# A change to a kernel

A Trainium2 kernel in Tile for eight cores. Each change is traced through the code before it is run; then its result is given, and at the end why.

## The inputs

From the reference program:

~~~python
D_MODEL = 1024
BATCH = 1
SEQ = 2048
DEPTH = 1
CTX_LEN = 256
GRID_W = 64
D_INNER = 2 * D_MODEL
W_POOL = D_INNER // 2
W_SSD = D_INNER - W_POOL
POOL_WINDOWS = (2, 4, 8, 16)
N_POOL_GROUPS = len(POOL_WINDOWS)
POOL_GROUP_W = W_POOL // N_POOL_GROUPS
SSD_HEADDIM = 64
SSD_HEADS = W_SSD // SSD_HEADDIM
SSD_GROUPS = 4
SSD_HEADS_PER_GROUP = SSD_HEADS // SSD_GROUPS
D_STATE = 128
D_CONV = 4
CONV_LEFT = D_CONV // 2
CHUNK = 128
N_DIR = 2
GN = SSD_GROUPS * D_STATE
CONV_DIM = W_SSD + 2 * GN
OFF_POOL_Z = W_POOL
OFF_SSD_Z = 2 * W_POOL
OFF_XBC = 2 * W_POOL + W_SSD
OFF_DT = OFF_XBC + CONV_DIM
PROJ_DIM = OFF_DT + N_DIR * SSD_HEADS
EPS = 1e-6
kernel_name = "hybrid_pool_ssd_prefix_dit_block"
_first_inputs = setup_float32
_narrow_inputs = setup_float32
~~~

The reference program's inputs, by name, type and shape, before any split over the cores:

~~~text
x: bfloat16 [1, 2048, 1024]
c: bfloat16 [1, 1024]
ctx: bfloat16 [1, 256, 1024]
c_ctx: bfloat16 [1024]
norm_w: bfloat16 [1, 1024]
w_ada: bfloat16 [1, 1024, 3072]
b_ada: bfloat16 [1, 3072]
w_in: bfloat16 [1, 1024, 5152]
conv_w: bfloat16 [1, 4, 2048]
conv_b: bfloat16 [1, 2048]
a_log: bfloat16 [1, 2, 16]
dt_bias: bfloat16 [1, 2, 16]
d_skip: bfloat16 [1, 16]
ssd_norm_w: bfloat16 [1, 1024]
pool_w: bfloat16 [1, 4, 256, 256]
pool_scale: bfloat16 [1, 1024]
w_out: bfloat16 [1, 2048, 1024]
final_norm_w: bfloat16 [1024]
~~~

## The kernel

This version passes the check below. Parts that the changes do not touch are left out, as marked.

~~~python
import ml_dtypes
import numpy as np
from concourse import bass, mybir
from concourse.libnrt import PhysicalAddress, get_dma_mask_from_physical, logical_to_physical_core_id
BF = mybir.dt.bfloat16
F32 = mybir.dt.float32
AF = mybir.ActivationFunctionType
OP = mybir.AluOpType
G8 = [list(range(8))]
ALL = ("core_a", "core_b", "hbm")
GRP = ("core_a", "core_b")
EPS = 1e-6
def input_shard_spec():
    return {
        "ctx": (None, ALL, None),
        "w_ada": (None, None, ALL),
        "b_ada": (None, ALL),
        "a_log": (None, None, GRP),
        "dt_bias": (None, None, GRP),
        "d_skip": (None, GRP),
        "pool_w": (None, GRP, None, "hbm"),
        "pool_scale": (None, ALL),
    }
def _tables():
    i = np.arange(128)
    ident = np.eye(128)
    uf = (i[:, None] <= i[None, :]).astype(np.float32)
    ub = (i[:, None] >= i[None, :]).astype(np.float32)
    cb = np.concatenate([ident, uf, ub], 1).astype(ml_dtypes.bfloat16)
    cf = np.concatenate([ident, uf, ub], 1).astype(np.float32)
    def box(n, w):
        m = np.zeros((n, n))
        for t in range(n):
            lo, hi = max(t - w // 2, 0), min(t + w - w // 2, n)
            m[lo:hi, t] = 1.0 / (hi - lo)
        return m
# ... lines 37 to 47 left out
def kernel(tc, ins, outs):
    nc = tc.nc
    out = outs[0]
    V, S, P, T = nc.vector, nc.scalar, nc.gpsimd, nc.tensor
    cb_np, cf_np, pool_np, hm_np = _tables()
    cb_d = nc.inline_tensor(cb_np, name="cb_table")
    cf_d = nc.inline_tensor(cf_np, name="cf_table")
    pool_d = nc.inline_tensor(pool_np, name="pool_table")
    half_d = nc.inline_tensor(hm_np, name="half_table")
    pid = nc.partition_id()
# ... lines 58 to 63 left out
    with contextlib.ExitStack() as es:
        big = es.enter_context(tc.tile_pool(name="big", bufs=1))
        sb = es.enter_context(tc.tile_pool(name="sb", bufs=1))
        dr = es.enter_context(tc.tile_pool(name="dr", bufs=1, space=bass.MemoryType.DRAM))
        ps = es.enter_context(tc.tile_pool(name="ps", bufs=1, space=bass.MemoryType.PSUM))
        def mm_ps(name="mm"):
            return ps.tile([128, 512], F32, name=name, tag="mm", bufs=4)
        def tr_ps(name="tr", dt=BF, n=1024):
            return ps.tile([128, n], dt, name=name, tag="tr", bufs=2)
        def sm_ps(name="sm"):
            return ps.tile([128, 512], F32, name=name, tag="sm", bufs=2)
        xc = big.tile([32, 1024], BF, name="xc", offset=130144)
        nc.sync.dma_start(out=xc[:], in_=ins["ctx"][0])
        rows1 = big.tile([27, 128], BF, name="rows1", offset=147552)
        S.dma_start(out=rows1[0:8, :], in_=ins["c"][0].rearrange("(k p) -> k p", p=128))
        S.dma_start(out=rows1[8:16, :], in_=ins["c_ctx"][:].rearrange("(k p) -> k p", p=128))
        S.dma_start(out=rows1[16:24, :], in_=ins["norm_w"][0].rearrange("(k p) -> k p", p=128))
        S.dma_start(out=rows1[24:27, :], in_=ins["b_ada"][0].rearrange("(k p) -> k p", p=128))
        cb = sb.tile([128, 384], BF, name="cb")
        nc.sync.dma_start(out=cb[:], in_=cb_d[:])
        xi = [big.tile([128, 1024], BF, name=f"xi{q}", offset=52800 + 2048 * q) for q in range(2)]
        for q in range(2):
            nc.sync.dma_start(out=xi[q][:], in_=x_in[0, bass.ds(pid * 128 + q * 1024, 128), :])
        wada = big.tile([128, 8, 384], BF, name="wada", offset=124000)
        nc.sync.dma_start(out=wada[:], in_=ins["w_ada"][0].rearrange("(k p) c -> p k c", p=128))
        warm = sb.tile([1, 8], F32, name="warm")
        V.memset(warm[:], 0.0)
        S.activation(warm[:], warm[:], AF.Silu)
        ident = cb[:, 0:128]
        cf = big.tile([128, 384], F32, name="cf", offset=144480)
        wu = big.tile([128, 8, 256], BF, name="wu", offset=115808)
        wraw = big.tile([128, 8, 904], BF, name="wraw", offset=66560)
        dtb_in = sb.tile([1, 8], BF, name="dtb_in")
        nc.sync.dma_start(out=dtb_in[:], in_=ins["dt_bias"][:].rearrange("a d h -> a (d h)"))
        al_in = sb.tile([128, 8], BF, name="al_in")
        nc.sync.dma_start(out=al_in[:], in_=ins["a_log"][:].rearrange("a d h -> (a d h)").partition_broadcast(128))
        dsk_in = sb.tile([128, 4], BF, name="dsk_in")
        nc.sync.dma_start(out=dsk_in[:], in_=ins["d_skip"][0].partition_broadcast(128))
        hmask = sb.tile([128, 2], F32, name="hmask")
        nc.sync.dma_start(out=hmask[:], in_=half_d[bass.ds(half * 128, 128), :])
        nc.sync.dma_start(out=cf[:], in_=cf_d[:])
        w_k = w_in[0].rearrange("(k p) c -> p k c", p=128)
        wdt32 = big.tile([128, 8, 32], BF, name="wdt32", offset=147040)
# ... lines 107 to 110 left out
        rows2 = big.tile([21, 128], BF, name="rows2", offset=147808)
# ... lines 112 to 116 left out
        P.dma_start(out=rows2[8:12, :], in_=cw[:, bass.ds(g * 128 + 1024, 128)])
        P.dma_start(out=rows2[12:16, :], in_=cw[:, bass.ds(g * 128 + 1536, 128)])
# ... lines 119 to 127 left out
        P.dma_start(out=rows2[20:21, :], in_=ins["pool_scale"][:])
        nwr = sb.tile([128, 256], BF, name="nwr")
        P.dma_start(
            out=nwr[:], in_=ins["ssd_norm_w"][0, bass.ds(g * 256, 256)].partition_broadcast(128)
        )
        cbr = sb.tile([128, 256], BF, name="cbr")
        V.memset(cbr[:], 0.0)
        P.dma_start(out=cbr[0:1, :], in_=cbias[bass.ds(g * 256, 256)].rearrange("(j p) -> j p", j=1))
        nc.sync.dma_start(out=wraw[:, :, 648:776], in_=w_k[:, :, bass.ds(g * 128 + 4608, 128)])
        wlin = big.tile([128, 2, 128], BF, name="wlin", offset=146528)
        ptab = sb.tile([128, 384], BF, name="ptab")
        ones_f = big.tile([128, 128], F32, name="ones_f", offset=146016)
        P.memset(ones_f[:], 1.0)
        ones_b = sb.tile([128, 128], BF, name="ones_b")
        P.memset(ones_b[:], 1.0)
        t1 = tr_ps("t1")
        T.transpose(t1[:, 0:27], rows1[:], ident[0:27, 0:27])
        cols1 = sb.tile([128, 27], F32, name="cols1")
        V.tensor_copy(cols1[:], t1[:, 0:27])
        silc = sb.tile([128, 2, 8], BF, name="silc")
# ... lines 148 to 158 left out
        modo = sb.tile([128, 3, 2], F32, name="modo")
# ... lines 160 to 165 left out
        hms = big.tile([128, 9, 8, 132], BF, name="hms", offset=148576)
        hcT = big.tile([128, 8, 32], BF, name="hcT", offset=65088)
        junk = [big.tile([128, 1024], BF, name=f"junk{q}", offset=o) for q, o in ((0, 63040), (1, 140384))]
        xn = [big.tile([128, 1024], BF, name=f"xn{q}", offset=56896 + 2048 * q) for q in range(3)]
        ss = [sb.tile([128, 1], F32, name=f"ss{q}") for q in range(3)]
        rs = [sb.tile([128, 1], F32, name=f"rs{q}") for q in range(3)]
        def rsqrt(dst, x, n=2):
            np_, w = x.shape[0], x.shape[1]
            uid[0] += 1
            hx = sb.tile([128, w], F32, name=f"rq_h{uid[0]}", tag=f"rq_h{w}", bufs=2)
            y = sb.tile([128, w], F32, name=f"rq_y{uid[0]}", tag=f"rq_y{w}", bufs=2)
            t = sb.tile([128, w], F32, name=f"rq_t{uid[0]}", tag=f"rq_t{w}", bufs=2)
# ... lines 178 to 181 left out
            for i in range(n):
# ... lines 183 to 187 left out
                V.scalar_tensor_tensor(dst if i == n - 1 else y, t, 1.5, y, OP.add, OP.mult)
        def norm_rows(src, dst, np_, j):
            if j == 0:
                V.scalar_tensor_tensor(
                    junk[1][0:np_, :], src, 1.0 / 1024.0, src, OP.mult, OP.mult, accum_out=ss[j][0:np_, :]
                )
            else:
                S.activation(junk[0][0:np_, :], src, AF.Square, scale=1.0 / 32.0, accum_out=ss[j][0:np_, :])
            V.tensor_scalar(ss[j][0:np_, :], ss[j][0:np_, :], EPS, None, OP.add)
            rsqrt(rs[j][0:np_, :], ss[j][0:np_, :])
            V.tensor_scalar(dst, src, rs[j][0:np_, :], None, OP.mult)
# ... lines 199 to 224 left out
        modv = sb.tile([128, 24, 2], F32, name="modv")
        hmA = big.tile([128, 8, 8, 132], BF, name="hmA", offset=0)
        hmB = big.tile([128, 8, 8, 132], BF, name="hmB", offset=16896)
        hmc = big.tile([128, 8, 8, 32], BF, name="hmc", offset=132192)
        with tc.collective(
            replica_groups=G8, shared_outs=[modv[:], hmA[:], hmc[:]], sems=3, stream="in"
        ) as cc:
# ... lines 232 to 248 left out
            )
            cc.wait_inc(cc.sems[0], i0, acquire=[modv[:]])
            cc.wait_inc(cc.sems[1], i1, acquire=[hmc[:]])
            cc.wait_inc(cc.sems[2], i2, acquire=[hmA[:]])
        sh_b = sb.tile([128, 8, 2], BF, name="sh_b")
        V.tensor_copy(sh_b[:], modv[:, 0:8, :])
        A = sb.tile([128, 2, 8], F32, name="A")
        for c_ in range(2):
            V.scalar_tensor_tensor(A[:, c_, :], modv[:, 8:16, c_], 1.0, cols1[:, 16:24], OP.add, OP.mult)
        V.tensor_copy(
            wraw[:, :, 0:8].rearrange("p k (d h) -> p k d h", d=2),
            wdt32[:].rearrange("p k (d h) -> p k d h", d=2)[:, :, :, bass.ds(g * 4, 4)],
        )
        wctx = big.tile([128, 8, 384], BF, name="wctx", offset=81024)
        wdtc = big.tile([128, 8, 8], BF, name="wdtc", offset=148064)
        wlat = big.tile([128, 8, 904], BF, name="wlat", offset=101344)
        V.tensor_tensor(
            wdtc[:], wraw[:, :, 0:8], A[:, 1, :].unsqueeze(2).broadcast_to([128, 8, 8]), OP.mult
        )
        for k in range(8):
            S.activation(wctx[:, k, :], wraw[:, k, 264:648], AF.Copy, scale=A[:, 1, k : k + 1])
        S.dma_start(out=wu[:], in_=w_k[:, :, bass.ds(g * 256, 256)])
        S.dma_start(out=wlin[:], in_=ins["pool_w"][0, 0].rearrange("(k p) c -> p k c", p=128))
        S.dma_start(out=wraw[:, :, 776:904], in_=w_k[:, :, bass.ds(pid * 128 + 1024, 128)])
        S.dma_start(out=ptab[:], in_=pool_d[bass.ds(g * 128, 128), :])
        wo = big.tile([128, 16, 1024], BF, name="wo", offset=33792)
        wo_d = ins["w_out"][0].rearrange("(k p) c -> p k c", p=128)
        for j in range(8):
            S.dma_start(out=wo[:, j * 2 : j * 2 + 2, :], in_=wo_d[:, j * 2 : j * 2 + 2, :])
        hmn = big.tile([128, 8, 256], BF, name="hmn", offset=136288)
        V.tensor_copy(hmn[:].rearrange("p k (r t) -> p r k t", r=8), hmc[:])
        for k in range(8):
            V.tensor_scalar(wlat[:, k, 0:264], wraw[:, k, 0:264], A[:, 0, k : k + 1], None, OP.mult)
        for k in range(8):
            V.tensor_scalar(wlat[:, k, 264:776], wraw[:, k, 264:776], A[:, 0, k : k + 1], None, OP.mult)
        bcol_ps = sm_ps("bcol_ps")
        ccols = [264, 392, 520, 648, 776]
        for j, c0 in enumerate(ccols):
            for k in range(8):
                T.matmul(
                    bcol_ps[:, j * 2 : j * 2 + 2],
                    wraw[:, k, c0 : c0 + 128],
                    sh_b[:, k, :],
                    start=(k == 0),
                    stop=(k == 7),
                )
        bcol = sb.tile([128, 5, 2], F32, name="bcol")
        V.tensor_copy(bcol[:], bcol_ps[:, 0:10])
        brow_ps = sm_ps("brow_ps")
        for c0, n, c_, o0 in ((0, 8, 0, 0), (0, 8, 1, 8), (8, 256, 0, 16)):
            for k in range(8):
                T.matmul(
                    brow_ps[0:1, o0 : o0 + n],
                    sh_b[:, k, c_ : c_ + 1],
                    wraw[:, k, c0 : c0 + n],
                    start=(k == 0),
                    stop=(k == 7),
                )
        brow_zs = sb.tile([128, 264], BF, name="brow_zs")
        V.memset(brow_zs[:], 0.0)
        V.tensor_copy(brow_zs[0:1, 8:264], brow_ps[0:1, 16:272])
        dtrow = sb.tile([1, 2, 8], F32, name="dtrow")
        V.tensor_tensor(
            dtrow[:],
            brow_ps[0:1, 0:16].rearrange("p (c m) -> p c m", c=2),
            dtb_in[:].unsqueeze(1).broadcast_to([1, 2, 8]),
            OP.add,
        )
        dtb_ps = sm_ps("dtb_ps")
        T.matmul(dtb_ps[:, 0:16], ones_f[0:1, :], dtrow[:].rearrange("p c m -> p (c m)"), start=True, stop=True)
        dtb = sb.tile([128, 2, 8], F32, name="dtb")
        V.tensor_copy(dtb[:], dtb_ps[:, 0:16])
        hal = sb.tile([128, 8, 4], BF, name="hal")
        P.tensor_copy(hal[:, :, 0:2], hmA[:, 7, :, 128:130])
        P.tensor_copy(hal[:, :, 2:3], hmA[:, 0, :, 130:131])
        t2 = tr_ps("t2")
        T.transpose(t2[:, 0:21], rows2[:], ident[0:21, 0:21])
        cols2 = sb.tile([128, 21], F32, name="cols2")
        V.tensor_copy(cols2[:], t2[:, 0:21])
        diag = big.tile([128, 16, 128], BF, name="diag", offset=97248)
        dcol = [[k * 2 for k in range(4)], [k * 2 + 1 for k in range(4)], [8, 9, 10, 11], [12, 13, 14, 15]]
        for ti in range(4):
            for k in range(4):
                j = dcol[ti][k]
                V.tensor_scalar(diag[:, ti * 4 + k, :], ident, cols2[:, j : j + 1], None, OP.mult)
        cbcol = [cols2[:, 16 + ti : 17 + ti] for ti in range(4)]
        diagd = sb.tile([128, 4, 128], BF, name="diagd")
        dsk = sb.tile([128, 4], F32, name="dsk")
        V.tensor_copy(dsk[:], dsk_in[:])
        for h in range(4):
            V.tensor_scalar(diagd[:, h, :], ident, dsk[:, h : h + 1], None, OP.mult)
        a8 = sb.tile([128, 8], F32, name="a8")
        grow = sb.tile([128, 1024], BF, name="grow")
        for kk in range(2):
            gp = mm_ps("gp")
            for k in range(4):
                dg = big.tile([128, 128], BF, name=f"dg{kk}{k}", offset=142432 + 256 * (k % 2))
                V.tensor_scalar(dg[:], ident, modv[:, 16 + kk * 4 + k, 0:1], None, OP.mult)
                T.matmul(gp[:, k * 128 : k * 128 + 128], ones_b[:], dg[:], start=True, stop=True)
            S.copy(grow[:, kk * 512 : kk * 512 + 512], gp[:])
        uT = [big.tile([128, 1027], BF, name=f"uT{t}", offset=87296 + 2080 * t) for t in range(4)]
        uTc = [big.tile([128, 259], BF, name=f"uTc{t}", offset=95616 + 544 * t) for t in range(3)]
        for t in range(3):
            P.memset(uTc[t][:, 0:2], 0.0)
            P.memset(uTc[t][:, 258:259], 0.0)
            pc = mm_ps("pc")
            for k in range(8):
                T.matmul(
                    pc[:, 0:256],
                    wctx[:, k, t * 128 : t * 128 + 128],
                    hmn[:, k, :],
                    start=(k == 0),
                    stop=(k == 7),
                )
            V.tensor_scalar(uTc[t][:, 2:258], pc[:, 0:256], bcol[:, t, 1:2], None, OP.add)
        dtv = sb.tile([128, 10, 8], F32, name="dtv")
        zs = sb.tile([128, 8, 256], BF, name="zs")
        for i in range(10):
            pz = mm_ps("pz")
            for k in range(8):
                if i < 2:
                    T.matmul(
                        pz[:, 0:8], hmn[:, k, i * 128 : i * 128 + 128], wdtc[:, k, :], start=(k == 0), stop=(k == 7)
                    )
                else:
                    T.matmul(
                        pz[:, 0:264], hmA[:, i - 2, k, 0:128], wlat[:, k, 0:264], start=(k == 0), stop=False
                    )
            if i >= 2:
                T.matmul(pz[:, 0:264], ones_b[:], brow_zs[:], start=False, stop=True)
            V.tensor_tensor(dtv[:, i, :], pz[:, 0:8], dtb[:, 1 if i < 2 else 0, :], OP.add)
            if i >= 2:
                S.activation(zs[:, i - 2, :], pz[:, 8:264], AF.Silu)
        dta = sb.tile([128, 10, 8], F32, name="dta")
        e_ = sb.tile([128, 10, 8], F32, name="e_")
        lg = sb.tile([128, 10, 8], F32, name="lg")
        po = sb.tile([128, 10, 8], F32, name="po")
        mk = sb.tile([128, 10, 8], mybir.dt.uint32, name="mk")
        dt = sb.tile([128, 10, 8], F32, name="dt")
        adt = sb.tile([128, 10, 8], F32, name="adt")
# ... lines 389 to 406 left out
        ac = sb.tile([128, 20, 8], F32, name="ac")
        V.tensor_copy(ac[:], ac_ps[:, 0:160])
        tot = ac[:, 10:20, :]
        dcy = sb.tile([128, 10, 8], F32, name="dcy")
        S.activation(dcy[:], tot, AF.Exp)
        tmp = sb.tile([128, 10, 8], F32, name="tmp")
        wst = sb.tile([128, 10, 8], F32, name="wst")
# ... lines 414 to 417 left out
        tots = sb.tile([128, 8, 8], F32, name="tots")
        V.tensor_copy(tots[:, :, 0:4], tot[:, 9:1:-1, 0:4])
        V.tensor_copy(tots[:, :, 4:8], tot[:, 2:10, 4:8])
        aft = sb.tile([128, 9, 8], F32, name="aft")
# ... lines 422 to 425 left out
        wend = sb.tile([128, 8, 8], F32, name="wend")
        V.tensor_tensor(wend[:, :, 0:4], aft[:, 7::-1, 0:4], wst[:, 2:10, 0:4], OP.mult)
        V.tensor_tensor(wend[:, :, 4:8], aft[:, 0:8, 4:8], wst[:, 2:10, 4:8], OP.mult)
        lnd = sb.tile([128, 8, 8], F32, name="lnd")
        acl = sb.tile([128, 8, 8], F32, name="acl")
        V.tensor_scalar(lnd[:], dt[:, 2:10, :], 1e-38, None, OP.max)
        S.activation(lnd[:], lnd[:], AF.Ln)
        V.tensor_tensor(acl[:], ac[:, 2:10, :], lnd[:], OP.subtract)
        acT_ps = ps.tile([128, 512], F32, name="acT_ps", tag="sm", bufs=2)
        T.transpose(acT_ps[0:64, 0:128], ac[:, 2:10, :].rearrange("p c m -> p (c m)"), cf[:, 0:128])
        acT = sb.tile([64, 128], F32, name="acT")
        V.tensor_copy(acT[:], acT_ps[0:64, 0:128])
        eaT = big.tile([64, 128], BF, name="eaT", offset=148192)
        S.activation(eaT[:], acT[:], AF.Exp)
        ea_d = dr.tile([64, 128], BF, name="ea_d")
        nc.sync.dma_start(out=ea_d[:], in_=eaT[:])
        ac_d = dr.tile([64, 128], F32, name="ac_d")
        nc.sync.dma_start(out=ac_d[:], in_=acT[:])
        for j in range(16):
            V.tensor_tensor(wo[:, j, :], wo[:, j, :], grow[:], OP.mult)
        P.tensor_copy(hms[:, 8, 0, 131:132], wo[:, 15, 0:1])
        with tc.collective(replica_groups=G8, shared_outs=[hmB[:]], sems=1, stream="in2") as cc:
            i3 = cc.remote_dma_broadcast_einops(
                hmB[:].rearrange("p r k t -> p r (k t)"),
# ... lines 450 to 490 left out
        SC = [big.tile([128, 2, 8, 128], BF, name=f"SC{i}", offset=sc_o[i]) for i in range(8)]
        ar_o = [132192, 136288, 140384, 144480, 148576, 87296, 91392, 132192]
        segs = {}
        def decay(i):
            AR = big.tile([128, 8, 128], F32, name=f"AR{i}", offset=ar_o[i])
            nc.sync.dma_start(
                out=AR[:].rearrange("p m l -> p (m l)"),
                in_=ac_d[i * 8 : i * 8 + 8, :].rearrange("m l -> (m l)").partition_broadcast(128),
            )
            nc.sync.dma_start(
                out=SC[i][:, 1].rearrange("p m l -> p (m l)"),
                in_=ea_d[i * 8 : i * 8 + 8, :].rearrange("m l -> (m l)").partition_broadcast(128),
            )
            for m in range(8):
                V.tensor_scalar(
                    AR[:, m, :], AR[:, m, :], acl[:, i, m : m + 1], lnd[:, i, m : m + 1], OP.subtract, OP.min
                )
            segs[i] = AR
        def decay_exp(i):
            S.activation(SC[i][:, 0], segs[i][:], AF.Exp, bias=zc[:])
        for i in range(5):
            decay(i)
        BT = sb.tile([128, 10, 128], BF, name="BT")
        CT = sb.tile([128, 8, 128], BF, name="CT")
        xt = sb.tile([128, 10, 256], BF, name="xt")
        Bt = sb.tile([128, 10, 128], BF, name="Bt")
        def conv_ch(t, src, o, n, dst):
            pv = mm_ps("pv")
            for k in range(4):
                T.matmul(pv[:, 0:n], diag[:, t * 4 + k, :], src[:, o + k : o + k + n], start=(k == 0), stop=(k == 3))
            S.activation(dst, pv[:, 0:n], AF.Silu, bias=cbcol[t])
        def conv_tok(src, o, i):
            pv = mm_ps("pvt")
            for t in range(2):
# ... lines 525 to 548 left out
        for j in range(2):
# ... lines 550 to 552 left out
            V.tensor_copy(Bt[:, j * 5 : j * 5 + 5, :], tb[:, 0:640])
        def weigh(eng, dst, i, w):
            eng.tensor_tensor(
                dst.rearrange("p (d h c) -> p d h c", d=2, h=4),
                xt[:, i, :].rearrange("p (h c) -> p h c", h=4).unsqueeze(1).broadcast_to([128, 2, 4, 64]),
                w.rearrange("p (d h) -> p d h", d=2).unsqueeze(3).broadcast_to([128, 2, 4, 64]),
                OP.mult,
            )
        xw = [
            big.tile([128, 512], BF, name=f"xw{i}", offset=(119904 + 1024 * i if i < 2 else 152672 + 1024 * (i - 2)))
            for i in range(10)
        ]
        for i in range(10):
            weigh(P if i >= 2 else V, xw[i][:], i, wst[:, i, :])
        hctx = sb.tile([128, 512], F32, name="hctx")
        def bcast8(ap):
            return ap.unsqueeze(2).broadcast_to([128, 8, 64])
        def v8(ap):
            return ap.rearrange("p (m c) -> p m c", m=8)
        with tc.high_priority():
            for s_ in range(2):
# ... lines 574 to 578 left out
                else:
                    dcx = sb.tile([128, 8], F32, name="dcx")
# ... lines 581 to 584 left out
            wsel = sb.tile([128, 8, 4], F32, name="wsel")
            asel = sb.tile([128, 4], F32, name="asel")
# ... lines 587 to 589 left out
            for i in range(8):
                xe = big.tile([128, 256], BF, name=f"xe{i}", offset=162912 + 512 * (i % 2))
# ... lines 592 to 598 left out
            htmp = sb.tile([128, 256], F32, name="htmp")
            esel = sb.tile([128, 256], BF, name="esel")
# ... lines 601 to 607 left out
            ercv = big.tile([128, 8, 256], BF, name="ercv", offset=119904)
# ... lines 609 to 613 left out
        for k in range(8):
            V.tensor_scalar(wlat[:, k, 776:904], wraw[:, k, 776:904], A[:, 0, k : k + 1], None, OP.mult)
        zp = sb.tile([128, 2048], BF, name="zp")
        def nat(a, n):
            return half * (2 * n) + n * a if a < 2 else (1 - half) * (2 * n) + n * (a - 2)
        for a in range(4):
            src = hmA if a < 2 else hmB
            pz = mm_ps("pzp")
            for k in range(8):
                T.matmul(
                    pz[:],
                    wlat[:, k, 776:904],
                    src[:, 4 * (a % 2) : 4 * (a % 2) + 4, k, 0:128],
                    start=(k == 0),
# ... lines 628 to 630 left out
        wuT = big.tile([128, 2, 1024], BF, name="wuT", offset=119904)
# ... lines 632 to 638 left out
        wul = big.tile([128, 8, 128], BF, name="wul", offset=160864)
        for kk in range(2):
# ... lines 641 to 656 left out
        vA = big.tile([128, 16, 128], BF, name="vA", offset=115808)
        for b in range(4):
            src, r0 = (hmA if b < 2 else hmB), (b % 2) * 4
            pv = mm_ps("pva")
            for j in range(4):
                for k in range(8):
# ... lines 663 to 668 left out
                    )
            S.copy(vA[:, b * 4 : b * 4 + 4, :], pv[:])
        zc = sb.tile([128, 1], F32, name="zc")
        V.tensor_scalar(zc[:], zp[:, bass.ds(nat(3, 512), 1)], 0.0, 0.0, OP.min, OP.max)
        for i in range(5):
            decay_exp(i)
# ... lines 675 to 677 left out
        def masked(i):
            gps = sm_ps("gps")
            T.matmul(gps[:, 0:128], BT[:, 2 + i, :], CT[:, i, :], start=True, stop=True)
            Gm = big.tile([128, 2, 128], BF, name=f"Gm{i}", offset=163936 + 512 * (i % 2))
            V.tensor_tensor(
                Gm[:],
                gps[:, 0:128].unsqueeze(1).broadcast_to([128, 2, 128]),
                cb[:, 128:384].rearrange("p (d l) -> p d l", d=2),
                OP.mult,
            )
            sv = SC[i][:, 0].rearrange("p (d h) l -> p d h l", d=2)
            V.tensor_tensor(sv, sv, Gm[:].unsqueeze(2).broadcast_to([128, 2, 4, 128]), OP.mult)
            (P if i >= 4 else V).tensor_tensor(
                SC[i][:, 1], SC[i][:, 1], CT[:, i : i + 1, :].broadcast_to([128, 8, 128]), OP.mult
            )
        dcp = sb.tile([128, 8, 8], F32, name="dcp")
        V.tensor_copy(dcp[:, :, 0:4], dcy[:, 2:10, 0:4])
        V.tensor_copy(dcp[:, :, 4:8], dcy[:, 9:1:-1, 4:8])
        hb = big.tile([128, 8, 512], BF, name="hb", offset=144480)
        with tc.high_priority():
            hcur = sb.tile([128, 512], F32, name="hcur0", tag="hcur", bufs=2)
            V.tensor_copy(hcur[:], hctx[:])
            oth = g * 2 + 1 - half
            V.tensor_copy(
                hcur[:].rearrange("p (d c) -> p d c", d=2)[:, bass.ds(1 - half, 1), :],
                ercv[:, bass.ds(oth, 1), :],
            )
            for s_ in range(8):
                P.tensor_copy(hb[:, s_, 0:256], hcur[:, 0:256])
                P.tensor_copy(hb[:, 7 - s_, 256:512], hcur[:, 256:512])
                if s_ == 7:
                    break
                pst = sm_ps("pst")
                T.matmul(pst[:, 0:256], Bt[:, 2 + s_, :], xw[2 + s_][:, 0:256], start=True, stop=True)
                T.matmul(pst[:, 256:512], Bt[:, 9 - s_, :], xw[9 - s_][:, 256:512], start=True, stop=True)
                hnew = sb.tile([128, 512], F32, name=f"hcur{s_ + 1}", tag="hcur", bufs=2)
                V.tensor_tensor(v8(hnew[:]), v8(hcur[:]), bcast8(dcp[:, s_, :]), OP.mult)
                V.tensor_tensor(hnew[:], hnew[:], pst[:], OP.add)
                hcur = hnew
        for i in range(8):
            masked(i)
        rb = big.tile([128, 64, 32], BF, name="rb", offset=0)
        nv = big.tile([128, 64, 32], BF, name="nv", offset=4096)
        tB = big.tile([128, 16, 128], BF, name="tB", offset=8192)
        psnd = big.tile([128, 2, 8, 128], BF, name="psnd", offset=16896)
        prcv = big.tile([128, 2, 8, 128], BF, name="prcv", offset=20992)
        def pool_branch():
            for b in range(4):
                for half_, dst in ((0, rb), (1, nv)):
# ... lines 727 to 782 left out
        xo = [big.tile([128, 1024], BF, name=f"xo{q}", offset=25088 + 2048 * q) for q in range(2)]
# ... lines 784 to 789 left out
        fw = big.tile([128, 1024], BF, name="fw", offset=29184)
        nc.sync.dma_start(out=fw[:], in_=ins["final_norm_w"][:].partition_broadcast(128))
        def ssd_round(q, snd):
            gts = []
            gs = sb.tile([128, 2, 4], F32, name="gs", tag="gs", bufs=2)
            for j in range(4):
                i = q * 4 + j
                py = sm_ps("py")
# ... lines 798 to 807 left out
                gt = big.tile([128, 256], BF, name=f"gt{i}", offset=31232 + 512 * j)
                V.tensor_tensor(gt[:], py[:, 0:256], zs[:, i, :], OP.mult)
                jg = big.tile([128, 256], BF, name=f"jg{i}", offset=33280)
# ... lines 811 to 814 left out
            for j in range(4):
# ... lines 816 to 823 left out
                )
        def out_pool(q):
            po_ = [mm_ps("po") for _ in range(2)]
            for n in range(2):
                T.matmul(po_[n][:], ident, xo[q][:, n * 512 : n * 512 + 512], start=True, stop=False)
                for r in range(8):
                    T.matmul(po_[n][:], prcv[:, q, r, :], wo[:, r, n * 512 : n * 512 + 512], start=False, stop=False)
            return po_
        def finish(q, rcv, po_):
            jk = big.tile([128, 1024], BF, name=f"jk{q}", offset=140384)
            ot = big.tile([128, 1024], BF, name=f"ot{q}", offset=(142432, 138336)[q])
# ... lines 835 to 845 left out
            fs = sb.tile([128, 2], F32, name=f"fs{q}")
            fr = sb.tile([128, 2], F32, name=f"fr{q}")
# ... lines 848 to 862 left out
            og = big.tile([128, 8, 1024], BF, name=f"og{q}", offset=(66560, 144480)[q])
# ... lines 864 to 893 left out
        for q in range(2):
            snd = big.tile([128, 2, 8, 64], BF, name=f"snd{q}", offset=12288 + 2048 * q)
            rcv = big.tile([128, 2, 8, 64], BF, name=f"rcv{q}", offset=160864 + 2048 * q)
# ... lines 897 to 906 left out
~~~

## The check

Each version is built for the chip and then run in the instruction-level simulator with its race detector on. The run must end, and the outputs must be finite and agree with the reference within bounds. A version can fail by a data race, a semaphore race, a deadlock, NaN or inf, wrong values, a read of memory that it has not written, or a refusal by the build. The simulator fills memory that was never written with NaN and refuses most reads of bytes that still belong to an earlier tile. Tile gives a tile its slot at its first write; tiles of one tag take their slots in the order in which the code first writes them, while other ready work may be reordered; a deadlock over slots is found when the kernel is built. The race detector takes semaphore waits and drains, with what follows from them, as order. Queue order serves between TensorE's matmuls and transposes, except in the row-tile case below; on another engine it does not order a compute instruction's write after an earlier compute instruction's read, whatever the distance. It also counts as data races, when nothing orders them, two engines on one PSUM bank and 32-partition quadrant, reads included; two matmuls from different row tiles of one tiling mode into one bank and quadrant; and two Pool instructions in which different Q7 cores both read or both write the same 16 partitions, the cores being counted from each operand's start partition. A wait on an engine's compute instruction covers its earlier compute instructions. Most reads of SBUF or PSUM bytes last written under another tensor's name are refused, padding included.

## Change 1, to the kernel above

~~~diff
--- before.py
+++ after.py
@@ -74,13 +74,13 @@
             return ps.tile([128, 512], F32, name=name, tag="sm", bufs=2)
         xc = big.tile([32, 1024], BF, name="xc", offset=130144)
         nc.sync.dma_start(out=xc[:], in_=ins["ctx"][0])
+        cb = sb.tile([128, 384], BF, name="cb")
+        S.dma_start(out=cb[:], in_=cb_d[:])
         rows1 = big.tile([27, 128], BF, name="rows1", offset=147552)
         S.dma_start(out=rows1[0:8, :], in_=ins["c"][0].rearrange("(k p) -> k p", p=128))
         S.dma_start(out=rows1[8:16, :], in_=ins["c_ctx"][:].rearrange("(k p) -> k p", p=128))
         S.dma_start(out=rows1[16:24, :], in_=ins["norm_w"][0].rearrange("(k p) -> k p", p=128))
         S.dma_start(out=rows1[24:27, :], in_=ins["b_ada"][0].rearrange("(k p) -> k p", p=128))
-        cb = sb.tile([128, 384], BF, name="cb")
-        nc.sync.dma_start(out=cb[:], in_=cb_d[:])
         xi = [big.tile([128, 1024], BF, name=f"xi{q}", offset=52800 + 2048 * q) for q in range(2)]
         for q in range(2):
             nc.sync.dma_start(out=xi[q][:], in_=x_in[0, bass.ds(pid * 128 + q * 1024, 128), :])
@@ -134,7 +134,7 @@
         V.memset(cbr[:], 0.0)
         P.dma_start(out=cbr[0:1, :], in_=cbias[bass.ds(g * 256, 256)].rearrange("(j p) -> j p", j=1))
         nc.sync.dma_start(out=wraw[:, :, 648:776], in_=w_k[:, :, bass.ds(g * 128 + 4608, 128)])
-        wlin = big.tile([128, 2, 128], BF, name="wlin", offset=146528)
+        wlin = sb.tile([128, 2, 128], BF, name="wlin")
         ptab = sb.tile([128, 384], BF, name="ptab")
         ones_f = big.tile([128, 128], F32, name="ones_f", offset=146016)
         P.memset(ones_f[:], 1.0)
@@ -250,74 +250,127 @@
             cc.wait_inc(cc.sems[0], i0, acquire=[modv[:]])
             cc.wait_inc(cc.sems[1], i1, acquire=[hmc[:]])
             cc.wait_inc(cc.sems[2], i2, acquire=[hmA[:]])
-        sh_b = sb.tile([128, 8, 2], BF, name="sh_b")
-        V.tensor_copy(sh_b[:], modv[:, 0:8, :])
-        A = sb.tile([128, 2, 8], F32, name="A")
-        for c_ in range(2):
-            V.scalar_tensor_tensor(A[:, c_, :], modv[:, 8:16, c_], 1.0, cols1[:, 16:24], OP.add, OP.mult)
-        V.tensor_copy(
-            wraw[:, :, 0:8].rearrange("p k (d h) -> p k d h", d=2),
-            wdt32[:].rearrange("p k (d h) -> p k d h", d=2)[:, :, :, bass.ds(g * 4, 4)],
-        )
-        wctx = big.tile([128, 8, 384], BF, name="wctx", offset=81024)
-        wdtc = big.tile([128, 8, 8], BF, name="wdtc", offset=148064)
-        wlat = big.tile([128, 8, 904], BF, name="wlat", offset=101344)
-        V.tensor_tensor(
-            wdtc[:], wraw[:, :, 0:8], A[:, 1, :].unsqueeze(2).broadcast_to([128, 8, 8]), OP.mult
-        )
-        for k in range(8):
-            S.activation(wctx[:, k, :], wraw[:, k, 264:648], AF.Copy, scale=A[:, 1, k : k + 1])
-        S.dma_start(out=wu[:], in_=w_k[:, :, bass.ds(g * 256, 256)])
-        S.dma_start(out=wlin[:], in_=ins["pool_w"][0, 0].rearrange("(k p) c -> p k c", p=128))
-        S.dma_start(out=wraw[:, :, 776:904], in_=w_k[:, :, bass.ds(pid * 128 + 1024, 128)])
-        S.dma_start(out=ptab[:], in_=pool_d[bass.ds(g * 128, 128), :])
+        P.tensor_copy(wu[:, 0, 0:1], hms[:, 8, 0, 130:131])
+        nc.sync.dma_start(out=wu[:], in_=w_k[:, :, bass.ds(g * 256, 256)])
+        nc.sync.dma_start(out=wlin[:], in_=ins["pool_w"][0, 0].rearrange("(k p) c -> p k c", p=128))
+        nc.sync.dma_start(out=wraw[:, :, 776:904], in_=w_k[:, :, bass.ds(pid * 128 + 1024, 128)])
+        nc.sync.dma_start(out=ptab[:], in_=pool_d[bass.ds(g * 128, 128), :])
         wo = big.tile([128, 16, 1024], BF, name="wo", offset=33792)
         wo_d = ins["w_out"][0].rearrange("(k p) c -> p k c", p=128)
         for j in range(8):
-            S.dma_start(out=wo[:, j * 2 : j * 2 + 2, :], in_=wo_d[:, j * 2 : j * 2 + 2, :])
-        hmn = big.tile([128, 8, 256], BF, name="hmn", offset=136288)
-        V.tensor_copy(hmn[:].rearrange("p k (r t) -> p r k t", r=8), hmc[:])
-        for k in range(8):
-            V.tensor_scalar(wlat[:, k, 0:264], wraw[:, k, 0:264], A[:, 0, k : k + 1], None, OP.mult)
-        for k in range(8):
-            V.tensor_scalar(wlat[:, k, 264:776], wraw[:, k, 264:776], A[:, 0, k : k + 1], None, OP.mult)
-        bcol_ps = sm_ps("bcol_ps")
-        ccols = [264, 392, 520, 648, 776]
-        for j, c0 in enumerate(ccols):
+            nc.sync.dma_start(out=wo[:, j * 2 : j * 2 + 2, :], in_=wo_d[:, j * 2 : j * 2 + 2, :])
+        with tc.manual_schedule(engines={mybir.EngineType.DVE, mybir.EngineType.PE}):
+            sh_b = sb.tile([128, 8, 2], BF, name="sh_b")
+            V.tensor_copy(sh_b[:], modv[:, 0:8, :])
+            A = sb.tile([128, 2, 8], F32, name="A")
+            for c_ in range(2):
+                V.scalar_tensor_tensor(A[:, c_, :], modv[:, 8:16, c_], 1.0, cols1[:, 16:24], OP.add, OP.mult)
+            wctx = big.tile([128, 8, 384], BF, name="wctx", offset=81024)
+            wdtc = big.tile([128, 8, 8], BF, name="wdtc", offset=148064)
+            wlat = big.tile([128, 8, 904], BF, name="wlat", offset=101344)
             for k in range(8):
-                T.matmul(
-                    bcol_ps[:, j * 2 : j * 2 + 2],
-                    wraw[:, k, c0 : c0 + 128],
-                    sh_b[:, k, :],
-                    start=(k == 0),
-                    stop=(k == 7),
-                )
-        bcol = sb.tile([128, 5, 2], F32, name="bcol")
-        V.tensor_copy(bcol[:], bcol_ps[:, 0:10])
-        brow_ps = sm_ps("brow_ps")
-        for c0, n, c_, o0 in ((0, 8, 0, 0), (0, 8, 1, 8), (8, 256, 0, 16)):
+                S.activation(wctx[:, k, 0:256], wraw[:, k, 264:520], AF.Copy, scale=A[:, 1, k : k + 1])
+            hmn = big.tile([128, 8, 256], BF, name="hmn", offset=136288)
+            V.tensor_copy(hmn[:].rearrange("p k (r t) -> p r k t", r=8), hmc[:])
             for k in range(8):
-                T.matmul(
-                    brow_ps[0:1, o0 : o0 + n],
-                    sh_b[:, k, c_ : c_ + 1],
-                    wraw[:, k, c0 : c0 + n],
-                    start=(k == 0),
-                    stop=(k == 7),
-                )
-        brow_zs = sb.tile([128, 264], BF, name="brow_zs")
-        V.memset(brow_zs[:], 0.0)
-        V.tensor_copy(brow_zs[0:1, 8:264], brow_ps[0:1, 16:272])
-        dtrow = sb.tile([1, 2, 8], F32, name="dtrow")
-        V.tensor_tensor(
-            dtrow[:],
-            brow_ps[0:1, 0:16].rearrange("p (c m) -> p c m", c=2),
-            dtb_in[:].unsqueeze(1).broadcast_to([1, 2, 8]),
-            OP.add,
-        )
-        dtb_ps = sm_ps("dtb_ps")
-        T.matmul(dtb_ps[:, 0:16], ones_f[0:1, :], dtrow[:].rearrange("p c m -> p (c m)"), start=True, stop=True)
-        dtb = sb.tile([128, 2, 8], F32, name="dtb")
-        V.tensor_copy(dtb[:], dtb_ps[:, 0:16])
+                V.tensor_scalar(wctx[:, k, 256:384], wraw[:, k, 520:648], A[:, 1, k : k + 1], None, OP.mult)
+            V.tensor_copy(
+                wraw[:, :, 0:8].rearrange("p k (d h) -> p k d h", d=2),
+                wdt32[:].rearrange("p k (d h) -> p k d h", d=2)[:, :, :, bass.ds(g * 4, 4)],
+            )
+            V.tensor_tensor(
+                wdtc[:], wraw[:, :, 0:8], A[:, 1, :].unsqueeze(2).broadcast_to([128, 8, 8]), OP.mult
+            )
+            for k in range(8):
+                V.tensor_scalar(wlat[:, k, 0:264], wraw[:, k, 0:264], A[:, 0, k : k + 1], None, OP.mult)
+            bcol_ps = sm_ps("bcol_ps")
+            ccols = [264, 392, 520, 648, 776]
+            for j, c0 in enumerate(ccols[0:3]):
+                for k in range(8):
+                    T.matmul(
+                        bcol_ps[:, j * 2 : j * 2 + 2],
+                        wraw[:, k, c0 : c0 + 128],
+                        sh_b[:, k, :],
+                        start=(k == 0),
+                        stop=(k == 7),
+                    )
+            bcol = sb.tile([128, 5, 2], F32, name="bcol")
+            V.tensor_copy(bcol[:, 0:3, :], bcol_ps[:, 0:6])
+            def bias_col(j):
+                bp = sm_ps("bp")
+                for k in range(8):
+                    T.matmul(
+                        bp[:, 0:2], wraw[:, k, ccols[j] : ccols[j] + 128], sh_b[:, k, :], start=(k == 0), stop=(k == 7)
+                    )
+                V.tensor_copy(bcol[:, j, :], bp[:, 0:2])
+            uT = [big.tile([128, 1027], BF, name=f"uT{t}", offset=87296 + 2080 * t) for t in range(4)]
+            uTc = [big.tile([128, 259], BF, name=f"uTc{t}", offset=95616 + 544 * t) for t in range(3)]
+            for t in range(3):
+                P.memset(uTc[t][:, 0:2], 0.0)
+                P.memset(uTc[t][:, 258:259], 0.0)
+                pc = mm_ps("pc")
+                for k in range(8):
+                    T.matmul(
+                        pc[:, 0:256],
+                        wctx[:, k, t * 128 : t * 128 + 128],
+                        hmn[:, k, :],
+                        start=(k == 0),
+                        stop=(k == 7),
+                    )
+                V.tensor_scalar(uTc[t][:, 2:258], pc[:, 0:256], bcol[:, t, 1:2], None, OP.add)
+            brow_ps = sm_ps("brow_ps")
+            for c0, n, c_, o0 in ((0, 8, 0, 0), (0, 8, 1, 8), (8, 256, 0, 16)):
+                for k in range(8):
+                    T.matmul(
+                        brow_ps[0:1, o0 : o0 + n],
+                        sh_b[:, k, c_ : c_ + 1],
+                        wraw[:, k, c0 : c0 + n],
+                        start=(k == 0),
+                        stop=(k == 7),
+                    )
+            brow_zs = sb.tile([128, 264], BF, name="brow_zs")
+            V.memset(brow_zs[:], 0.0)
+            V.tensor_copy(brow_zs[0:1, 8:264], brow_ps[0:1, 16:272])
+            dtrow = sb.tile([1, 2, 8], F32, name="dtrow")
+            V.tensor_tensor(
+                dtrow[:],
+                brow_ps[0:1, 0:16].rearrange("p (c m) -> p c m", c=2),
+                dtb_in[:].unsqueeze(1).broadcast_to([1, 2, 8]),
+                OP.add,
+            )
+            dtb_ps = sm_ps("dtb_ps")
+            T.matmul(dtb_ps[:, 0:16], ones_f[0:1, :], dtrow[:].rearrange("p c m -> p (c m)"), start=True, stop=True)
+            dtb = sb.tile([128, 2, 8], F32, name="dtb")
+            V.tensor_copy(dtb[:], dtb_ps[:, 0:16])
+            for k in range(8):
+                V.tensor_scalar(wlat[:, k, 264:776], wraw[:, k, 264:776], A[:, 0, k : k + 1], None, OP.mult)
+            bias_col(3)
+            dtv = sb.tile([128, 10, 8], F32, name="dtv")
+            zs = sb.tile([128, 8, 256], BF, name="zs")
+            for i in range(10):
+                pz = mm_ps("pz")
+                for k in range(8):
+                    if i < 2:
+                        T.matmul(
+                            pz[:, 0:8], hmn[:, k, i * 128 : i * 128 + 128], wdtc[:, k, :], start=(k == 0), stop=(k == 7)
+                        )
+                    else:
+                        T.matmul(
+                            pz[:, 0:264], hmA[:, i - 2, k, 0:128], wlat[:, k, 0:264], start=(k == 0), stop=False
+                        )
+                if i >= 2:
+                    T.matmul(pz[:, 0:264], ones_b[:], brow_zs[:], start=False, stop=True)
+                V.tensor_tensor(dtv[:, i, :], pz[:, 0:8], dtb[:, 1 if i < 2 else 0, :], OP.add)
+                if i >= 2:
+                    S.activation(zs[:, i - 2, :], pz[:, 8:264], AF.Silu)
+            grow = sb.tile([128, 1024], BF, name="grow")
+            for kk in range(2):
+                gp = mm_ps("gp")
+                for k in range(4):
+                    dg = big.tile([128, 128], BF, name=f"dg{kk}{k}", offset=142432 + 256 * (k % 2))
+                    V.tensor_scalar(dg[:], ident, modv[:, 16 + kk * 4 + k, 0:1], None, OP.mult)
+                    T.matmul(gp[:, k * 128 : k * 128 + 128], ones_b[:], dg[:], start=True, stop=True)
+                S.copy(grow[:, kk * 512 : kk * 512 + 512], gp[:])
         hal = sb.tile([128, 8, 4], BF, name="hal")
         P.tensor_copy(hal[:, :, 0:2], hmA[:, 7, :, 128:130])
         P.tensor_copy(hal[:, :, 2:3], hmA[:, 0, :, 130:131])
@@ -338,47 +391,6 @@
         for h in range(4):
             V.tensor_scalar(diagd[:, h, :], ident, dsk[:, h : h + 1], None, OP.mult)
         a8 = sb.tile([128, 8], F32, name="a8")
-        grow = sb.tile([128, 1024], BF, name="grow")
-        for kk in range(2):
-            gp = mm_ps("gp")
-            for k in range(4):
-                dg = big.tile([128, 128], BF, name=f"dg{kk}{k}", offset=142432 + 256 * (k % 2))
-                V.tensor_scalar(dg[:], ident, modv[:, 16 + kk * 4 + k, 0:1], None, OP.mult)
-                T.matmul(gp[:, k * 128 : k * 128 + 128], ones_b[:], dg[:], start=True, stop=True)
-            S.copy(grow[:, kk * 512 : kk * 512 + 512], gp[:])
-        uT = [big.tile([128, 1027], BF, name=f"uT{t}", offset=87296 + 2080 * t) for t in range(4)]
-        uTc = [big.tile([128, 259], BF, name=f"uTc{t}", offset=95616 + 544 * t) for t in range(3)]
-        for t in range(3):
-            P.memset(uTc[t][:, 0:2], 0.0)
-            P.memset(uTc[t][:, 258:259], 0.0)
-            pc = mm_ps("pc")
-            for k in range(8):
-                T.matmul(
-                    pc[:, 0:256],
-                    wctx[:, k, t * 128 : t * 128 + 128],
-                    hmn[:, k, :],
-                    start=(k == 0),
-                    stop=(k == 7),
-                )
-            V.tensor_scalar(uTc[t][:, 2:258], pc[:, 0:256], bcol[:, t, 1:2], None, OP.add)
-        dtv = sb.tile([128, 10, 8], F32, name="dtv")
-        zs = sb.tile([128, 8, 256], BF, name="zs")
-        for i in range(10):
-            pz = mm_ps("pz")
-            for k in range(8):
-                if i < 2:
-                    T.matmul(
-                        pz[:, 0:8], hmn[:, k, i * 128 : i * 128 + 128], wdtc[:, k, :], start=(k == 0), stop=(k == 7)
-                    )
-                else:
-                    T.matmul(
-                        pz[:, 0:264], hmA[:, i - 2, k, 0:128], wlat[:, k, 0:264], start=(k == 0), stop=False
-                    )
-            if i >= 2:
-                T.matmul(pz[:, 0:264], ones_b[:], brow_zs[:], start=False, stop=True)
-            V.tensor_tensor(dtv[:, i, :], pz[:, 0:8], dtb[:, 1 if i < 2 else 0, :], OP.add)
-            if i >= 2:
-                S.activation(zs[:, i - 2, :], pz[:, 8:264], AF.Silu)
         dta = sb.tile([128, 10, 8], F32, name="dta")
         e_ = sb.tile([128, 10, 8], F32, name="e_")
         lg = sb.tile([128, 10, 8], F32, name="lg")
@@ -430,7 +442,7 @@
         acl = sb.tile([128, 8, 8], F32, name="acl")
         V.tensor_scalar(lnd[:], dt[:, 2:10, :], 1e-38, None, OP.max)
         S.activation(lnd[:], lnd[:], AF.Ln)
-        V.tensor_tensor(acl[:], ac[:, 2:10, :], lnd[:], OP.subtract)
+        V.tensor_tensor(acl[:], lnd[:], ac[:, 2:10, :], OP.subtract)
         acT_ps = ps.tile([128, 512], F32, name="acT_ps", tag="sm", bufs=2)
         T.transpose(acT_ps[0:64, 0:128], ac[:, 2:10, :].rearrange("p c m -> p (c m)"), cf[:, 0:128])
         acT = sb.tile([64, 128], F32, name="acT")
@@ -441,8 +453,8 @@
         nc.sync.dma_start(out=ea_d[:], in_=eaT[:])
         ac_d = dr.tile([64, 128], F32, name="ac_d")
         nc.sync.dma_start(out=ac_d[:], in_=acT[:])
-        for j in range(16):
-            V.tensor_tensor(wo[:, j, :], wo[:, j, :], grow[:], OP.mult)
+        for j in range(8):
+            P.tensor_tensor(wo[:, j, :], wo[:, j, :], grow[:], OP.mult)
         P.tensor_copy(hms[:, 8, 0, 131:132], wo[:, 15, 0:1])
         with tc.collective(replica_groups=G8, shared_outs=[hmB[:]], sems=1, stream="in2") as cc:
             i3 = cc.remote_dma_broadcast_einops(
@@ -501,13 +513,10 @@
                 out=SC[i][:, 1].rearrange("p m l -> p (m l)"),
                 in_=ea_d[i * 8 : i * 8 + 8, :].rearrange("m l -> (m l)").partition_broadcast(128),
             )
-            for m in range(8):
-                V.tensor_scalar(
-                    AR[:, m, :], AR[:, m, :], acl[:, i, m : m + 1], lnd[:, i, m : m + 1], OP.subtract, OP.min
-                )
             segs[i] = AR
         def decay_exp(i):
-            S.activation(SC[i][:, 0], segs[i][:], AF.Exp, bias=zc[:])
+            for m in range(8):
+                S.activation(SC[i][:, 0, m, :], segs[i][:, m, :], AF.Exp, bias=nacl[:, i, m : m + 1])
         for i in range(5):
             decay(i)
         BT = sb.tile([128, 10, 128], BF, name="BT")
@@ -563,7 +572,7 @@
             for i in range(10)
         ]
         for i in range(10):
-            weigh(P if i >= 2 else V, xw[i][:], i, wst[:, i, :])
+            weigh(V, xw[i][:], i, wst[:, i, :])
         hctx = sb.tile([128, 512], F32, name="hctx")
         def bcast8(ap):
             return ap.unsqueeze(2).broadcast_to([128, 8, 64])
@@ -616,6 +625,7 @@
         zp = sb.tile([128, 2048], BF, name="zp")
         def nat(a, n):
             return half * (2 * n) + n * a if a < 2 else (1 - half) * (2 * n) + n * (a - 2)
+        bias_col(4)
         for a in range(4):
             src = hmA if a < 2 else hmB
             pz = mm_ps("pzp")
@@ -670,11 +680,15 @@
             S.copy(vA[:, b * 4 : b * 4 + 4, :], pv[:])
         zc = sb.tile([128, 1], F32, name="zc")
         V.tensor_scalar(zc[:], zp[:, bass.ds(nat(3, 512), 1)], 0.0, 0.0, OP.min, OP.max)
+        nacl = sb.tile([128, 8, 8], F32, name="nacl")
+        V.tensor_scalar(nacl[:], acl[:], zc[:], None, OP.add)
         for i in range(5):
             decay_exp(i)
         for i in range(5, 8):
             decay(i)
             decay_exp(i)
+        def carry(i):
+            P.tensor_tensor(SC[i][:, 1], SC[i][:, 1], CT[:, i : i + 1, :].broadcast_to([128, 8, 128]), OP.mult)
         def masked(i):
             gps = sm_ps("gps")
             T.matmul(gps[:, 0:128], BT[:, 2 + i, :], CT[:, i, :], start=True, stop=True)
@@ -686,9 +700,8 @@
                 OP.mult,
             )
             sv = SC[i][:, 0].rearrange("p (d h) l -> p d h l", d=2)
-            V.tensor_tensor(sv, sv, Gm[:].unsqueeze(2).broadcast_to([128, 2, 4, 128]), OP.mult)
-            (P if i >= 4 else V).tensor_tensor(
-                SC[i][:, 1], SC[i][:, 1], CT[:, i : i + 1, :].broadcast_to([128, 8, 128]), OP.mult
+            V.scalar_tensor_tensor(
+                sv, sv, 3e38, Gm[:].unsqueeze(2).broadcast_to([128, 2, 4, 128]), OP.min, OP.mult
             )
         dcp = sb.tile([128, 8, 8], F32, name="dcp")
         V.tensor_copy(dcp[:, :, 0:4], dcy[:, 2:10, 0:4])
@@ -703,8 +716,8 @@
                 ercv[:, bass.ds(oth, 1), :],
             )
             for s_ in range(8):
-                P.tensor_copy(hb[:, s_, 0:256], hcur[:, 0:256])
-                P.tensor_copy(hb[:, 7 - s_, 256:512], hcur[:, 256:512])
+                S.copy(hb[:, s_, 0:256], hcur[:, 0:256])
+                S.copy(hb[:, 7 - s_, 256:512], hcur[:, 256:512])
                 if s_ == 7:
                     break
                 pst = sm_ps("pst")
@@ -714,6 +727,10 @@
                 V.tensor_tensor(v8(hnew[:]), v8(hcur[:]), bcast8(dcp[:, s_, :]), OP.mult)
                 V.tensor_tensor(hnew[:], hnew[:], pst[:], OP.add)
                 hcur = hnew
+        for i in range(8):
+            carry(i)
+        for j in range(8, 16):
+            P.tensor_tensor(wo[:, j, :], wo[:, j, :], grow[:], OP.mult)
         for i in range(8):
             masked(i)
         rb = big.tile([128, 64, 32], BF, name="rb", offset=0)
~~~

### Trace

1. The diff, hunk by hunk:
   - (a) `cb` is loaded from the S queue, earlier.
   - (b) `wlin` moves from `big` at 146528 into `sb` (512 bytes).
   - (c) A new `P.tensor_copy(wu[:, 0, 0:1], hms[:, 8, 0, 130:131])` appears, and the `wu`, `wlin`, `wraw[776:904]`, `ptab` and `wo` loads go to sync.
   - (d) Modulation, biases, `uTc`, `dtv`/`zs` and `grow` move into `tc.manual_schedule` for DVE and PE. `wctx` is split between S and V. `bcol` is built in parts through `bias_col` (tag sm).
   - (e) `acl` changes sign.
   - (f) `wo` scaling moves to P: rows 0-7 there, rows 8-15 after the state loop.
   - (g) `decay` loses its subtract and min. `decay_exp` takes bias `nacl` per m. `nacl` is new (256 bytes).
   - (h) `weigh` runs wholly on V.
   - (i) `bias_col(4)` comes before the `zp` loop.
   - (j) `carry` takes the C product out of `masked`, onto P. `masked` clamps at 3e38.
   - (k) The `hb` copies go to S.

2. Space. By the printed offsets `big` ends with `hms`: 148576 + 9·8·132·2 = 167584. Printed `sb` tiles, padded to 32 bytes: up to `grow` 7680, with `zs` 12096, through `acT` 17760, through `Bt` 30048, `zp` 37920, `hcur` 42304, `gs`/`fs`/`fr` 42496; one set of rsqrt tiles adds 192, giving 42688. That is 210272 before and 211040 after the 768 bytes of growth. The Trainium skill's SBUF page leaves about 208 KiB, about 212,800 bytes, so about 1,800 remain for tiles and offsets in lines left out. No overflow is shown, but it is not fully excluded.

3. Hunk (c): who wrote `hms[:, 8, 0, 130]`? The writing lines are left out. Slot 8's column 131 has its printed write just before collective "in2". Column 130 is the halo column that `hal` reads in `hmA`. Nothing printed leaves it unwritten, and the verdict cannot rest on an unseen line. The `wu` load then rewrites the copied byte pair; both go through the tile `wu`, so Tile orders them. The operand is SBUF, which is legal on Pool.

4. The sync loads. `wo` covers 33792..66560, over `xi` (52800..56896), `xn`, `junk0` and `hcT`. Could waiting there block something those tiles need? Their readers feed the first collective and precede in the code; they need nothing from the later sync DMAs, such as those of `ea_d`, `ac_d` and `AR`. No cycle.

5. Hunk (d), PSUM slots. The sm order is `bcol_ps`, `brow_ps`, `dtb_ps`, `bp`, with two slots. `dtb_ps` needs `bcol_ps` released: its reader `V.tensor_copy(bcol[:, 0:3, :], bcol_ps[:, 0:6])` is earlier on DVE. `bp` needs `brow_ps` released: its readers are the `brow_zs` copy and `dtrow`, both earlier on DVE. The mm order is `pc` ×3, `pz` ×10, `gp` ×2, with four slots. `pz` of i=1 reuses `pc` 0, evacuated by an earlier V add; i=9 reuses i=5's slot, which waits for the V add and the Silu on S, and S is outside the fixed order. `gp` waits likewise. No cycle.

6. Hunk (d), data order in the fixed queues. Does an in-order instruction need a later one?
   - PE's `bcol` uses `sh_b`, the first V instruction.
   - `pc` for t=0,1 reads `wctx` 0:256 from S, which needs `A`, also earlier. For t=2 it reads 256:384 from V: source 520:648, matching 264+256.
   - `brow` reads `wraw[0:8]`, filled from `wdt32` earlier on V; the `wdtc` and `wlat[0:264]` products come after that fill as well.
   - `dg` k=2 reuses k=0's bytes at 142432, and k=0's matmul is earlier on PE.
   
   This closes.

7. `bcol` completeness. Slices 0-2 come from columns 0:6, slice 3 from `bias_col(3)`, slice 4 from `bias_col(4)`, called after the `wraw[776:904]` load and before the `zp` loop, the remaining consumer of channel 4. Could a tile already have taken `wraw`'s bytes (66560..81024) by then? The line before, `V.tensor_scalar(wlat[:, k, 776:904], wraw[:, k, 776:904], ...`, reads the same columns, also after `decay(0..4)`, and `decay(5..7)` and `og` come later. `sh_b` sits in `sb` under its own name.

8. Signs. Now `acl = lnd - ac`, `zc` is exactly 0, so `nacl` equals `acl`. `exp(AR + nacl)` = exp(ac_l − ac_s + ln dt_s), the former value without the clamp. Shapes: `SC[i][:, 0, m, :]` and `segs[i][:, m, :]` are [128,128], the bias [128,1] F32. `nacl` is assigned before the first `decay_exp` call.

9. The lost clamp. On the kept side the exponent's decay part is at most 0, so the former min changed only rounding there. On the masked side it may exceed 88, and the exp may become inf. Does inf reach NaN? `masked` does min 3e38 before the multiply, so inf becomes 3e38. `Gm` there is the score times 0 from `cb`, so the product is 3e38·0 = 0. VectorE computes in FP32, and 3e38 fits. All kept entries stay below 3e38. Outputs stay finite; only the intermediate SC may hold inf.

10. AR bytes. AR7 shares 132192 with AR0. AR0's reader is `decay_exp(0)`, and Tile releases after the eight m activations. SC half 0 is written only by the exp and half 1 by the `ea_d` load, both before `masked` and `carry`.

11. Hunk (k). `hb` (144480..152672) covers AR3 and AR4, read by `decay_exp(3)` and `(4)`, now on the same engine S. Could high priority queue the `hb` copy ahead of them? `hb` gets its bytes only once those readers release, and they precede in the code, so the copy comes after them. `hcur` rotates two slots; the V reader and the S copies both finish before reuse by Tile's dependencies.

12. Hunk (f). `P.tensor_copy(hms[:, 8, 0, 131:132], wo[:, 15, 0:1])` now carries an unscaled value into column 131, written there before as a late trigger only; reads seen use columns 0:131. The send merely leaves earlier, and `hmB` (16896..33792) has no earlier printed tenant. Rows 8-15 are scaled before the `out_pool` and `ssd_round` code, rows 0-7 earlier still, each once. All P operands are full 128 partitions from 0, so each Q7 core keeps to its own 16. GpSimd touches SBUF only.

13. Hunk (j), operands. `scalar_tensor_tensor` has all inputs in SBUF from partition 0, with Gm broadcast over h. `carry` runs once per i = 0..7 over all eight m, in place; the old `masked` did the same product once. `weigh` on V already had this form for i < 2.

14. Weighing. No step reached a certain fault. The riskiest new access is the unclamped exp, closed by `sv, sv, 3e38, ... OP.min, OP.mult`, with the `hms` column read next because its writer is unseen, then the SBUF margin. The forecast is that the version passes, with residual risk from inf on the way and from the left-out lines.

Verdict before the run: it passes the check (chance of passing: 70 in 100).

### Result

The version was refused by the build.

~~~text
AssertionError: scalar_tensor_tensor: in1 lowers to [[256, 128], [128, 2], [0, 4], [1, 128]], which has 3 free dimensions of more than one element; the compiler back end takes at most two besides the partition dimension (contiguous dimensions merge: slice or rearrange the operand so that they do, or issue one scalar_tensor_tensor per outer index) (the compiler back end: "ScalarTensorTensor instruction requires 2D or 3D inputs")
~~~

## Trying a fix

The build refuses `in1` of a `scalar_tensor_tensor`. Its pattern `[[256, 128], [128, 2], [0, 4], [1, 128]]` is `Gm[:].unsqueeze(2).broadcast_to([128, 2, 4, 128])` in `masked`: a row of 2·128 = 256 elements over 128 partitions, then d with step 128, h with step 0, l with step 1. The repeated h lies between d and l, so nothing merges and three free dimensions remain, one above the limit. `sv` merges, because its d, h and l are contiguous. The change set this off by turning the `V.tensor_tensor` product into a `scalar_tensor_tensor` for the 3e38 clamp; step 13 checked its memory and partitions, not its dimension count. A repair can keep the clamp and give `in1` two free dimensions. One instruction per direction d does so. The other printed `scalar_tensor_tensor` calls need at most two.

~~~diff
--- before.py
+++ after.py
@@ -700,8 +700,9 @@
                 OP.mult,
             )
-            sv = SC[i][:, 0].rearrange("p (d h) l -> p d h l", d=2)
-            V.scalar_tensor_tensor(
-                sv, sv, 3e38, Gm[:].unsqueeze(2).broadcast_to([128, 2, 4, 128]), OP.min, OP.mult
-            )
+            for d in range(2):
+                sv = SC[i][:, 0, d * 4 : d * 4 + 4, :]
+                V.scalar_tensor_tensor(
+                    sv, sv, 3e38, Gm[:, d : d + 1, :].broadcast_to([128, 4, 128]), OP.min, OP.mult
+                )
         dcp = sb.tile([128, 8, 8], F32, name="dcp")
         V.tensor_copy(dcp[:, :, 0:4], dcy[:, 2:10, 0:4])
~~~

For each d, `in1` becomes [256, 128], [0, 4], [1, 128], two free dimensions, and `sv` takes the four heads 4d to 4d + 3 that the old view paired with `Gm[:, d]`. The two halves are disjoint and together cover all eight, each clamped and multiplied once. No tile or byte is added. The risk left is a fault that the refusal hid: the `hms` column 130 read, the `sb` space, or an order in the manual schedule. Chance of passing: 77 in 100.

The patched version produced NaN or inf.

~~~text
concourse.bass_interp.WorkerFailure: Worker process crashed during simulation: 1 (exit code 1), 4 (exit code 1), 5 (exit code 1), 7 (exit code 1), 8 (exit code 1)
Worker 1 raised bass_rust.NonfiniteError: dt.float32@AR0_861_set+256:[[1024, 128], [1, 128]]_acted has 847 nonfinite elements, 5.169677734375%
(The other workers' errors are in this exception's `raised`, and on stderr.)
~~~

### A second try, on top of the first

The first cause held: the build no longer refuses the version, and a fault it hid now shows. Worker 1 stops on `AR0`, offset 256 of a 1024-element row, so m=2, read as [128, 128]; 847 of its 16384 activation results are nonfinite, the 5.169677734375%. The exp in `decay_exp` computes exp(ac_l − ac_s + ln dt_s) for every l. On the side that `cb` masks later, ac_l lies above ac_s, so the exponent can pass 88 and give inf. The clamp in `masked` comes one instruction too late, since the simulator refuses the activation result itself; step 9 took that inf for harmless. The change set this off by dropping the `OP.min` in `decay`. A repair must bound AR before the exp: AR at most ac_s, which is the old bound `lnd` after the bias. In `decay` this serves all eight i and leaves the subtraction folded into the bias `nacl`.

~~~diff
--- before.py
+++ after.py
@@ -514,4 +514,7 @@
                 in_=ea_d[i * 8 : i * 8 + 8, :].rearrange("m l -> (m l)").partition_broadcast(128),
             )
+            V.tensor_tensor(
+                AR[:], AR[:], ac[:, 2 + i, :].unsqueeze(2).broadcast_to([128, 8, 128]), OP.min
+            )
             segs[i] = AR
         def decay_exp(i):
~~~

After the min, AR + `nacl` is at most `lnd` up to rounding, so every exp is at most about dt and finite. On the kept side ac_l is already at most ac_s, so values stay. Column 2 + i of `ac` matches `acl[:, i]`; both inputs start at partition 0 and no tile is added. The 3e38 clamp merely becomes idle. Left are whatever else runs after the first exp, rounding, and a likely rebinding of nothing in the left-out lines. Chance of passing: 80 in 100.

The patched version passed the check.

The passing run confirms both repairs together; the patched version was not run on a chip. They cure both faults for the check and add no needless order. By the printed arithmetic the clamp in `masked` already turned a masked inf into 3e38 and the product into 0, so the second repair removes an inf in an intermediate, and no run shows that an output would have been wrong without it. V regains one `OP.min` pass over AR per i, where eight instructions stood, and the 3e38 clamp is idle, so the former `V.tensor_tensor` could replace the split pair; no run tested that. The last forecast's "likely rebinding of nothing" was a guess at left-out lines, where `ac` cannot be seen.

## Why change 1 failed

Two rules decide the case. The first comes from the build's message: after contiguous dimensions merge, a `scalar_tensor_tensor` input keeps at most two free dimensions of more than one element. Before the change the same broadcast of `Gm` went to `V.tensor_tensor`, which the build accepted.

The second comes from the first patched run: the simulator stops at an activation that yields inf or NaN, whatever a later instruction would make of it. Before the change `OP.subtract, OP.min` bounded every exponent by `lnd` ahead of the exp, on the masked side too.

On a chip. The build refuses this version, so no program exists and nothing reaches a chip.

The trace in hindsight. Step 13 is true as far as it goes: "`scalar_tensor_tensor` has all inputs in SBUF from partition 0, with Gm broadcast over h." It checked memory and start partition, and never counted the operand's free dimensions, although the opcode had changed under an unchanged access pattern. The printed shape and broadcast give the count; only knowledge of the builder shows that it is one too many.

Step 9 saw that the exp might give inf and followed it to a finite product, but "only the intermediate SC may hold inf" was enough to fail the check. No run reached a verdict on its arithmetic after the exp, since the patched version bounds AR first. Step 14 rightly ranked the unclamped exp as the riskiest access, then took as its closure the line that the build refused and that comes after the exp. Step 2's worry, the `sb` margin, did not come true: the patched version, which adds no tile, was built and passed.

To carry over. When an edit swaps `tensor_tensor` for `scalar_tensor_tensor`, merge the contiguous dimensions of each operand, broadcast or not, and count the free ones of more than one element that remain: the builder takes at most two. When an edit moves a clamp from before an exp to after it, check that the exponent cannot overflow anywhere, the masked side included, and bound it before the exp where it can, because the simulator judges the activation's own result.
